# A change to a kernel

A Trainium2 kernel in raw Bass. Each change is traced through the code before it is run; then its result is given, and at the end why.

## The inputs

From the reference program:

~~~python
D_MODEL = 1024
BATCH = 1
SEQ = 512
DEPTH = 1
GRID_W = 64
CTX_LEN = 256
GLA_HEADS = 4
GLA_DK = 64
GLA_DV = 128
GLA_KEY = GLA_HEADS * GLA_DK
GLA_VAL = GLA_HEADS * GLA_DV
GLA_RANK = 16
GLA_CHUNK = 64
GATE_NORMALIZER = 16.0
POOL_WINDOWS = (2, 4, 8, 16)
POOL_GROUPS = 4
POOL_CH = 128
POOL_WIDTH = POOL_GROUPS * POOL_CH
N_BRANCHES = 2
N_EXPERTS = 16
D_EXPERT = 1024
EC_CAPACITY = 2
EPS = 1e-6
CTX_COLS = (GLA_KEY, GLA_VAL, GLA_RANK, GLA_RANK)
N_CTX_COLS = GLA_KEY + GLA_VAL + 2 * GLA_RANK
ALL_COLS = (N_CTX_COLS, GLA_KEY, GLA_VAL, POOL_WIDTH, N_BRANCHES * D_MODEL)
D_IN = N_CTX_COLS + GLA_KEY + GLA_VAL + POOL_WIDTH + N_BRANCHES * D_MODEL
DEPTH_2 = 2
HEAD_DIM = 64
ROPE_THETA = 10000.0
NORM_EPS = 1e-6
QUERY_BLOCK = 128
N_MEM = 256
SWA_HEADS = 8
SWA_KV_HEADS = 2
SWA_WINDOW = 128
NSA_HEADS = 8
NSA_KV_GROUPS = 2
NSA_CMP_BLOCK = 32
NSA_CMP_STRIDE = 16
NSA_SEL_BLOCK = 64
NSA_N_SEL = 16
NSA_WINDOW = 512
NSA_FORCE_BONUS = 1e4
MLA_HEADS = 8
N_BRANCH = 3
def setup_inputs(seed=0):
    out = dict(first_inputs(seed))
    for name, value in second_inputs(seed + 1).items():
        if name != "x":
            out[name + "_2"] = value
    return out
def setup_inputs(seed=0):
    import zlib
    import numpy as np
    out = dict(_drawn_inputs(seed))
    spreads = {}
    factors = {'ctx': 2.72,
     'c_ctx': 3.761,
     'norm1_g': 6.382,
     'norm2_g': 7.023,
     'b_decay': 6.935,
     'gla_norm_g': 8.0,
     'swa_sinks_2': 5.187,
     'nsa_pe_k_2': 8.0,
     'nsa_pe_v_2': 2.712,
     'mla_q_norm_2': 4.65,
     'mla_kv_norm_2': 2.802,
     'norm_xattn_2': 3.425}
    for name, (base, spread) in spreads.items():
        noise = np.random.default_rng([zlib.crc32(name.encode()), seed]).standard_normal(out[name].shape)
        drawn = base * np.exp(spread * noise) if base else spread * noise
        out[name] = jnp.asarray(drawn.astype(out[name].dtype))
    for name, factor in factors.items():
        out[name] = (out[name] * factor).astype(out[name].dtype)
    return out
~~~

## The kernel

This version passes the check below. Parts that the changes do not touch are left out, as marked.

~~~python
from contextlib import ExitStack
import concourse.bass as bass
from concourse import mybir
import numpy as np
F32 = mybir.dt.float32
I32 = mybir.dt.int32
U32 = mybir.dt.uint32
ALU = mybir.AluOpType
ACT = mybir.ActivationFunctionType
AX = mybir.AxisListType
P = 128
T, D, CTX, MEM = 512, 1024, 256, 256
KD, TT = D // P, T // P
# ... lines 14 to 18 left out
HEADS, HD = 8, 64
# ... lines 20 to 35 left out
def numbered(stages):
    first, n = {}, 0
    for name, count in stages:
        first[name] = n
# ... lines 40 to 47 stand in the diff
    ("rms_mix", 1), ("a_fm", 10), ("v", 4), ("ot0", 4), ("merge0", 16),
    ("kcvc", 2), ("b_fm", 12), ("cmp", 4), ("ot1", 4), ("merge1", 16),
    ("kr", 2), ("lat", 5), ("rms_q", 1), ("rms_kv", 1), ("q_fm", 16), ("k_fm", 8), ("v_mla", 4),
    ("ot2", 4), ("merge2", 16), ("out", 8),
    ("rms_x", 1), ("rms_m", 1), ("xq", 4), ("xk", 4), ("xv", 2), ("ot3", 4), ("xo", 8),
# ... lines 53 to 63 left out
    at, n = {}, 0
    for name, width in parts:
        at[name] = (n, width)
# ... lines 67 to 107 left out
    same = (r[:, None] // CHUNK) == (r[None, :] // CHUNK)
# ... lines 109 to 124 left out
def two_blocks(nc, stream, xT_d, ctxT_d, memT_d, pos_d, cst_d, cs1_d, cse_d, inv_d, pr1_d, pr2_d, out_d):
    ctx = ExitStack()
    with ctx:
        def sb(name, shape, dt=F32):
            return ctx.enter_context(nc.sbuf_tensor(name, shape, dt))
        def sem(name):
            return ctx.enter_context(nc.semaphore(name))
# ... lines 132 to 141 left out
        bank = ctx.enter_context(nc.psum_tensor("bank", [P, 8, 512], F32))
# ... lines 143 to 156 left out
        hc = carve(2048, "p (k t) -> p k t", k=KD)
# ... lines 158 to 162 left out
        vall = carve(3072, "p (m t) -> p m t", m=6)
# ... lines 164 to 170 left out
        decay = carve(48, "p (d c) -> p d c", d=4)
        gT = carve(2048, "p (m t) -> p m t", m=4)
# ... lines 173 to 175 left out
        SS = poolreg.rearrange("p (d c e) -> p d c e", d=4, c=12)
# ... lines 177 to 182 left out
        kdT = yflat[:, 0:3072].rearrange("p (m d c) -> p m d c", m=6, d=4)
# ... lines 184 to 201 left out
        cosT, sinT, cosM, sinM = [carve(T) for _ in range(4)]
        pr2 = carve(N_PR2)
        Q = carve(4096, "p (m t) -> p m t", m=8)
        K = carve(4096, "p (m t) -> p m t", m=8)
# ... lines 206 to 211 left out
        probs = carve(3 * T, "p (b n) -> p b n", b=3)
        probsT = carve(2 * T, "p (b n) -> p b n", b=2)
# ... lines 214 to 220 left out
        nmax, nbias, den, esink, rden, coef = [small[:, i, :] for i in range(6)]
        nsink = carve(8)
# ... lines 223 to 245 left out
        made1, taken1 = sem("made1"), sem("taken1")
        made2, taken2 = sem("made2"), sem("taken2")
# ... lines 248 to 261 left out
        masked = sem("masked")
        intra_done = sem("intra_done")
# ... lines 264 to 269 stand in the diff
        sel_ready, xs_taken = sem("sel_ready"), sem("xs_taken")
        gate_made, up_made, silu_made = sem("gate_made"), sem("up_made"), sem("silu_made")
# ... lines 272 to 276 left out
        scored, biased, exped, cmp_masked = sem("scored"), sem("biased"), sem("exped"), sem("cmp_masked")
# ... lines 278 to 290 left out
            def bank(self, n):
                return bank[:, BANK0 + n % BANKS, :]
            def wait_made(self, eng, n):
                eng.wait_ge(self.made_sem, self.base + n + 1)
            def wait_taken(self, eng, n):
                eng.wait_ge(self.taken_sem, self.base + n + 1)
        def units():
            out = []
            for qt in range(TT):
                for hh in range(HEADS):
                    g, t = hh // 4, hh % 4
# ... lines 302 to 308 stand in the diff
                for branch in range(3):
# ... lines 310 to 316 stand in the diff
                                     v=[vcmp[0:NCMP, :]], vc=64 * g)
                        else:
                            u.update(q=Q[r, 4 + t, P * qt:P * qt + P], k=K[r, branch - 1, 0:P * (qt + 1)],
                                     nk=P * (qt + 1), kind="causal", vc=64 * g,
                                     v=[vtok[:, j, P * branch:P * branch + P] for j in range(qt + 1)])
                        out.append(u)
            for qt in range(TT):
                for hh in range(HEADS):
                    out.append(dict(sec=2, qt=qt, h=hh, q=Q[0:MLA_D, hh, P * qt:P * qt + P],
                                    k=K[0:MLA_D, hh, 0:P * (qt + 1)], nk=P * (qt + 1), scale=MLA_D ** -0.5,
                                    kind="causal", v=[vmla[:, j, P * (hh // 2):P * (hh // 2) + P] for j in range(qt + 1)],
                                    vc=64 * (hh % 2),
                                    sink=None, gate=None, first=True, col=64 * hh, last=hh == HEADS - 1))
            for qt in range(TT):
                for hh in range(4):
                    out.append(dict(sec=3, qt=qt, h=hh, q=Q[:, hh, P * qt:P * qt + P], k=K[:, hh, 0:MEM], nk=MEM,
                                    scale=P ** -0.5, kind="full",
                                    v=[vmla[:, j, P * hh:P * hh + P] for j in range(2)], vc=0,
                                    sink=None, gate=None, first=True, col=P * hh, last=hh == 3))
# ... lines 336 to 341 left out
        N_UNITS = len(UNITS)
# ... lines 343 to 347 left out
        def _(sp):
# ... lines 349 to 357 left out
        @block.tensor
        def _(pe):
# ... lines 360 to 365 stand in the diff
                    if s == self.seen:
                        pe.wait_ge(landed[s % RING], self.rot0 * 16 + 16 * (s // RING + 1))
                        self.seen += 1
                    a = ring[:, s % RING, (self.pos % SLOT) * P:(self.pos % SLOT + n) * P]
# ... lines 370 to 375 stand in the diff
                def finish(self, tiles, slots):
# ... lines 377 to 385 left out
            W = [None]
            N = [None]
            def mm(out, lhsT, rhs, start, stop, loose=False, hold=False):
                ins = pe.matmul(out, lhsT, rhs, start=start, stop=stop, skip_group_check=loose)
                return ins
            def release():
                n = W[0].pending()
                if n:
                    pe.drain().then_inc(slot_read, n)
            def begin(n):
                if n >= BANKS:
                    N[0].wait_taken(pe, n - BANKS)
                return N[0].bank(n)
            def gemm(n, rhs, nk, width=T, m=P):
                b = begin(n)
                for k in range(nk):
                    ins = mm(b[0:m, 0:width], W[0].tile(), rhs(k), k == 0, k == nk - 1)
                ins.then_inc(N[0].made_sem, 1)
                release()
            def gemm_tok(n0, lhs, count, nk, width):
                quads = [W[0].tile(4) for _ in range(nk)]
                for m in range(count):
                    b = begin(n0 + m)
                    for k in range(nk):
                        ins = mm(b[:, 0:width], lhs(k, m), quads[k][:, 0:width], k == 0, k == nk - 1)
                    ins.then_inc(N[0].made_sem, 1)
                release()
# ... lines 413 to 423 left out
            for i in range(3):
# ... lines 425 to 430 left out
                ins.then_inc(made1, 1)
                release()
            for i in range(3):
                N[0].wait_taken(pe, n1("ada", i))
# ... lines 435 to 437 left out
                ins.then_inc(made1, 1)
            rms_sum(n1("rms_x"), 0, KD)
            rms_sum(n1("rms_c"), KD, KD, CTX)
            xh = lambda k: h[:, k, :]
# ... lines 442 to 445 left out
            def gemm2(n):
                ws = [W[0].tile() for _ in range(KD)]
                for i, (src, w) in enumerate(((xh, T), (ch, CTX))):
                    b = begin(n + i)
                    for k in range(KD):
                        ins = mm(b[:, 0:w], ws[k], src(k), k == 0, k == KD - 1)
                    ins.then_inc(made1, 1)
                release()
            gemm2(n1("k", 0))
            gemm2(n1("k", 2))
# ... lines 456 to 465 stand in the diff
                pe.wait_ge(pooled, g + 1)
                mm(b, pr1[:, pwo + P * g:pwo + P * (g + 1)], pT[:, g, :], True, True).then_inc(made1, 1)
            wuo = PR1["wup"][0]
# ... lines 469 to 492 stand in the diff
            def intra(u):
                hh, m = u // 4, u % 4
                pe.wait_ge(masked, u + 1)
                for dr in range(2):
                    ins = mm(bank[:, hh, P * m:P * (m + 1)], vall[:, 2 + m, P * hh:P * (hh + 1)], pmask[:, u % 2, dr, :],
                             m == 0 and dr == 0, False, loose=True)
# ... lines 499 to 508 left out
            for u in range(17):
                if u < 16:
# ... lines 511 to 513 left out
                    for dr in range(2):
                        d = 2 * dr + hh // 2
                        ins = mm(b[:, P * dr:P * (dr + 1)], km[r, d, P * m:P * (m + 1)], qm[r, d, P * m:P * (m + 1)],
                                 True, True, loose=True)
                    ins.then_inc(made1, 1)
                if u >= 1:
                    intra(u - 1)
            for hh in range(4):
                b = begin(n1("rms_o", hh))
                pe.wait_ge(o_squared, hh + 1)
                mm(b, c_("ones"), osq[:, hh, :], True, True).then_inc(made1, 1)
            pe.wait_ge(o_made, 4)
            def merge(name, b_no, branches, rhs, first):
# ... lines 527 to 533 left out
            N[0].wait_taken(pe, n1("merge", 31))
# ... lines 535 to 539 left out
            for m in range(TT):
                for half in range(2):
# ... lines 542 to 544 left out
                    ins.then_inc(made1, 1)
# ... lines 546 to 602 left out
            for p in range(8):
                for i, src in enumerate((slot, affT)):
                    b = begin(n1("selw", 2 * p + i))
                    mm(b, cse[0:E, so + P * p:so + P * p + P], src, True, True).then_inc(made1, 1)
            N[0].wait_taken(pe, n1("selw", 15))
            for t in range(8):
# ... lines 609 to 611 left out
                ins.then_inc(made1, 1)
            rms_sum(n1("rms_f"), 3 * KD, KD)
            with pe.Fori(0, LAYERS) as l:
# ... lines 615 to 617 left out
                ub = l * N_UNITS
                sq0 = l * SQ_LAYER + SQ_ONE
                def rope(name, n_tiles, rhs, nk, perm, raw, m=P):
                    for i, (what, j) in enumerate(rope_order(n_tiles)):
                        if what == "raw":
                            gemm(no(name, i), rhs, nk)
                        else:
                            b = begin(no(name, i))
                            N[0].wait_taken(pe, no(name, rope_order(n_tiles).index(("raw", j))))
                            mm(b[0:m, :], c_(perm)[0:m, 0:m], raw(j)[0:m], True, True).then_inc(made2, 1)
# ... lines 628 to 670 stand in the diff
                            ins.then_inc(made2, 1)
                    N[0].wait_taken(pe, no(f"ot{sec}", 3))
                def merge(b_no):
# ... lines 674 to 695 left out
                mm(b[:, 0:NCMP], p2("w2k"), cmp1[:, 0, 0:NCMP], True, True).then_inc(made2, 1)
                b = begin(no("cmp", 3))
                mm(b[0:NCMP, 0:P], cmp1[:, 1, 0:NCMP], p2("w2v"), True, True).then_inc(made2, 1)
# ... lines 699 to 704 left out
                mm(b, c_("permM"), lat[:, 5, :], True, True).then_inc(made2, 1)
# ... lines 706 to 744 left out
            for k in range(KD):
                pe.wait_ge(squared, SQ_ONE + LAYERS * SQ_LAYER + k + 1)
                mm(b, c_("ones"), sq[:, k % 2, :], k == 0, k == KD - 1).then_inc(summed, 1)
            pe.drain().then_inc(made1, 1)
        @block.scalar
        def _(act):
# ... lines 751 to 753 left out
            act.dma_start(hc, ctxT_d).then_inc(loaded, 16)
# ... lines 755 to 766 left out
            def inv_root(N, n, slot_, features, width=T):
                N.wait_made(act, n)
                act.activation(rstd[:, slot_, 0:width], N.bank(n)[:, 0:width], ACT.Ln, bias=c_("eps"),
                               scale=1.0 / features).then_inc(N.taken_sem, 1)
# ... lines 771 to 776 left out
            act.activation(c2[:, :, 0:2], p1("c2").rearrange("p (k c) -> p k c", c=2), ACT.Silu).then_inc(c2_ready, 1)
            squares(lambda k: x[:, k, :], KD, 0)
            squares(lambda k: hc[:, k, :], KD, KD, CTX)
# ... lines 780 to 789 stand in the diff
                act.drain()
                act.activation(las[:, 1, :], las[:, 1, :], ACT.Exp, scale=-1.0)
# ... lines 792 to 795 left out
                act.activation(decay[:, d, :], las[:, 0, :].rearrange("p (c t) -> p c t", c=12)[:, :, 63 if d < 2 else 0],
                               ACT.Exp, scale=s)
                act.activation(qe[:, d, :], las[:, 0, CTX:], ACT.Exp, scale=s)
# ... lines 799 to 806 stand in the diff
            N.wait_taken(act, n1("s", 15))
            for hh in range(4):
                n = n1("rms_o", hh)
# ... lines 810 to 812 left out
                act.activation(rstd[:, hh % 2, :], N.bank(n), ACT.Ln, bias=c_("eps"), scale=1.0 / DV
                               ).then_inc(taken1, 1)
                act.drain()
                act.activation(rstd[:, hh % 2, :], rstd[:, hh % 2, :], ACT.Exp, scale=-0.5).then_inc(rstd_o, 1)
# ... lines 817 to 823 left out
            N.wait_taken(act, n1("merge", 31))
# ... lines 825 to 830 left out
            act.activation(aff[:, 1, :, :], aff[:, 0, :, :], ACT.Exp).then_inc(affe, 1)
            with act.Fori(0, E // 2) as pair:
                for half in range(2):
                    act.wait_ge(gate_made, pair * 2 + (half + 1))
                    act.activation(sg[:, half, :], bank[:, half, :], ACT.Silu).then_inc(silu_made, 1)
                for half in range(2):
                    act.wait_ge(a_turned, pair * 2 + (half + 1))
                    act.activation(aT[:, 4 * half:4 * half + 4, :].rearrange("p k c -> p (k c)"),
                                   bank[:, 4 + half, :], ACT.Copy).then_inc(aT_ready, 1)
# ... lines 840 to 845 left out
            with act.Fori(0, LAYERS) as l:
                N = Numbers(LAY, made2, taken2, l * N_LAY)
                no = N.no
                ub = l * N_UNITS
# ... lines 850 to 856 stand in the diff
                            act.wait_ge(biased, ub + n + 1)
                            if s >= 3:
                                act.wait_ge(turned, ub + n - 2)
# ... lines 860 to 883 stand in the diff
                squares(lambda k: x[:, k, :], KD, sq0)
# ... lines 885 to 890 left out
                for i in range(2):
                    N.wait_made(act, no("cmp", i))
                    act.activation(cmp1[:, i, 0:NCMP], N.bank(no("cmp", i))[:, 0:NCMP], ACT.Silu
                                   ).then_inc(taken2, 1)
# ... lines 895 to 921 left out
            act.wait_ge(made1, N_ONE + 1)
            act.activation(rstd[:, 0, :], bank[:, BANK0, :], ACT.Ln, bias=c_("eps"), scale=1.0 / D)
            act.drain()
            act.activation(rstd[:, 0, :], rstd[:, 0, :], ACT.Exp, scale=-0.5).then_inc(rstd_made, 1)
# ... lines 926 to 930 left out
        def _(pool):
# ... lines 932 to 971 left out
        def _(dve):
# ... lines 973 to 975 left out
            def take(N, n, out, src=None, m=P, width=512):
                N.wait_made(dve, n)
                dve.tensor_copy(out, N.bank(n)[0:m, 0:width] if src is None else src).then_inc(N.taken_sem, 1)
# ... lines 979 to 994 left out
            for i in range(3):
                n = n1("adaT", i)
                N.wait_made(dve, n)
                dve.tensor_tensor(mods[:, 16 * i:16 * i + 16, :].rearrange("p (j q) c -> p j q c", j=4),
                                  N.bank(n).rearrange("p (q j r) -> p j q r", q=4, j=4)[:, :, :, 0:2],
                                  p1("ada_b")[:, 16 * i:16 * i + 16].rearrange("p (j q c) -> p j q c", j=4, c=1)
                                  .to_broadcast([P, 4, 4, 2]), ALU.add).then_inc(taken1, 1)
# ... lines 1002 to 1013 left out
            for g in range(4):
# ... lines 1015 to 1017 left out
                dve.tensor_copy(pu[g].rearrange("p (r c) -> p r c", r=ROWS)[:, :, 8:72],
                                N.bank(n1("pool", g)).rearrange("p (r c) -> p r c", r=ROWS)).then_inc(taken1, 1)
                dr().then_inc(pool_in, 1)
            for j in range(2):
                take(N, n1("k", 2 * j), kall[:, j, CTX:])
                take(N, n1("k", 2 * j + 1), kall[:, j, 0:CTX], width=CTX)
            take(N, n1("r"), rbuf[:, CTX:])
            take(N, n1("r", 1), rbuf[:, 0:CTX], width=CTX)
# ... lines 1026 to 1034 stand in the diff
                                  ).then_inc(taken1, 1)
            for d in range(4):
# ... lines 1037 to 1043 stand in the diff
                dr().then_inc(la_in, 1)
                dve.wait_ge(la_log, d + 1)
# ... lines 1046 to 1060 left out
                mid, last = (31, 63) if d < 2 else (32, 0)
# ... lines 1062 to 1066 left out
                pr = d % 2
                dve.tensor_tensor(kd, kd, kall[:, pr, :], ALU.mult).then_inc(kd_made, 1)
# ... lines 1069 to 1076 stand in the diff
                                    ).then_inc(taken1, 1)
            dve.memset(SS[:, :, 0, :], 0.0)
            dve.memset(rbuf, 0.0)
            dr()
            for i in range(11):
                for d_ in range(2):
                    n = n1("kv", 2 * i + d_)
# ... lines 1084 to 1096 stand in the diff
                n = n1("s", u)
                N.wait_made(dve, n)
                if u >= 2:
                    dve.wait_ge(intra_done, u - 1)
                for d_ in range(2):
# ... lines 1102 to 1105 left out
                dr().then_inc(taken1, 1)
            for hh in range(4):
                dve.wait_ge(rstd_o, hh + 1)
# ... lines 1109 to 1114 stand in the diff
                if not first:
                    dr()
# ... lines 1117 to 1121 left out
                else:
                    dve.tensor_tensor(tmp[:, :], half, N.bank(n), ALU.mult)
                    dr()
                    dve.tensor_tensor(y[:, t, :], y[:, t, :], tmp[:, :], ALU.add).then_inc(N.taken_sem, 2)
# ... lines 1126 to 1128 left out
            for t in range(8):
                n = n1("out", t)
                N.wait_made(dve, n)
                dve.scalar_tensor_tensor(out=x[:, t, :], in0=N.bank(n), scalar=mods[:, 16 + t, 0:1], in1=x[:, t, :],
                                         op0=ALU.mult, op1=ALU.add).then_inc(taken1, 1)
# ... lines 1134 to 1144 left out
            dve.tensor_tensor(aff[:, 0, :, :], lg, stat[:, 0, :].rearrange("p (m o) -> p m o", o=1)
                              .to_broadcast([P, TT, E]), ALU.subtract).then_inc(taken1, 1)
# ... lines 1147 to 1202 left out
            for p in range(8):
# ... lines 1204 to 1206 left out
                dve.tensor_scalar(tmp[:, :], N.bank(a), ce_("cidx"), None, ALU.is_equal).then_inc(taken1, 1)
                dr()
                dve.tensor_tensor(selw[:, p, :], tmp[:, :], N.bank(b), ALU.mult).then_inc(taken1, 1)
            for t in range(8):
                n = n1("scatter", t)
                N.wait_made(dve, n)
                dve.scalar_tensor_tensor(out=x[:, t, :], in0=N.bank(n), scalar=mods[:, 40 + t, 0:1], in1=x[:, t, :],
                                         op0=ALU.mult, op1=ALU.add).then_inc(taken1, 1)
# ... lines 1215 to 1226 left out
            for i, (s_, c_t, f, sg_) in enumerate(((sinT, cosT, "freq", "sign"), (sinM, cosM, "freqM", "signM"))):
# ... lines 1228 to 1241 left out
                dve.tensor_scalar(c_t, c_t, -2.0, 1.0, ALU.mult, ALU.add)
                dr()
            with dve.Fori(0, LAYERS) as l:
                N = Numbers(LAY, made2, taken2, l * N_LAY)
# ... lines 1246 to 1259 stand in the diff
                            dve.tensor_tensor(rope2, N.bank(n), sin_, ALU.mult)
                            dr()
# ... lines 1262 to 1272 stand in the diff
                                if u["kind"] == "window" and nk > P:
                                    dve.tensor_tensor(S[:, 0:P], S[:, 0:P], c_("recent"), ALU.add)
                                dr()
                            if u["kind"] == "cmp":
# ... lines 1277 to 1289 stand in the diff
                                dve.wait_ge(exped, ub + n + 1)
                                dve.scalar_tensor_tensor(out=probs[:, n % 3, 0:nk], in0=probs[:, n % 3, 0:nk], scalar=1.0,
# ... lines 1292 to 1301 stand in the diff
                                dve.tensor_tensor(den[:, c8], den[:, c8], esink[:, c8], ALU.add)
                                dr()
                            if u["kind"] == "cmp":
                                dve.tensor_scalar(den[:, c8], den[:, c8], 1e-30, None, ALU.max)
# ... lines 1306 to 1308 left out
                            if u["first"] and u["h"] == 0 and u["qt"] >= 2:
                                N.wait_made(dve, no(f"ot{sec}", u["qt"] - 2))
                            if u["gate"] is None:
                                ins = dve.tensor_scalar(dst, O, rden[:, c8], None, ALU.mult)
                            else:
                                qt_, gc = u["gate"]
                                gate = sgate[:, qt_, gc:gc + 1]
# ... lines 1316 to 1323 left out
                            if u["last"]:
                                dr().then_inc(tok_done, 1)
                dve.wait_ge(loaded_pr2, l * 16 + 16)
                dve.tensor_scalar(nsink, p2("sinks"), -1.0, None, ALU.mult)
# ... lines 1328 to 1334 stand in the diff
                dve.wait_ge(sgate_made, l + 1)
# ... lines 1336 to 1342 left out
                def blocks(i, name):
                    src = K[:, 2 + i, :]
                    win = bass.AP(tensor=src.tensor, offset=src.offset, ap=[list(src.ap[0]), [1, 32], [16, NCMP]])
                    dve.tensor_tensor(cmpb, win, p2(name).rearrange("p (j o) -> p j o", o=1)
# ... lines 1347 to 1353 stand in the diff
                take(N, no("cmp", 3), vcmp[0:NCMP, :], m=NCMP, width=P)
                attend(1)
                for t in range(8):
                    merge(N, "merge1", t, 2 * t, False, g0 + 8 + t + 1)
# ... lines 1358 to 1364 left out
                dve.tensor_tensor(lat[:, 5, :], rope1[:, 0, :], rope2, ALU.add).then_inc(taken2, 1)
# ... lines 1366 to 1381 left out
                def residual(name):
                    for t in range(8):
                        n = no(name, t)
                        N.wait_made(dve, n)
                        dve.tensor_tensor(x[:, t, :], N.bank(n), x[:, t, :], ALU.add).then_inc(taken2, 1)
# ... lines 1387 to 1413 left out
def weight_stream(w):
    stream = np.zeros((SLOTS, P, SLOT * P), np.float32)
    at = [0]
    def put(block, tiles=1):
# ... lines 1418 to 1425 left out
    def quads(m, k):
# ... lines 1427 to 1429 left out
        at[0] = slots * SLOT
    ada, win = w["ada_w"][0], w["w_in"][0]
# ... lines 1432 to 1457 left out
        for half, name in ((0, "w_gate_e"), (0, "w_up_e"), (1, "w_gate_e"), (1, "w_up_e"),
                           (0, "w_down_e"), (1, "w_down_e")):
# ... lines 1460 to 1462 left out
    for l in range(LAYERS):
# ... lines 1464 to 1469 left out
        def merge(b, name):
# ... lines 1471 to 1493 left out
        for hh in range(HEADS):
            fm(w["mla_w_q_b_2"][l], MLA_D * hh, 3, MLA_D)
        for hh in range(HEADS):
# ... lines 1497 to 1567 left out
~~~

## The check

Each version is built for the chip and then run in the instruction-level simulator with its race detector on. The run must end, and the outputs must be finite and agree with the reference within bounds. A version can fail by a data race, a semaphore race, a deadlock, NaN or inf, wrong values, a read of memory that it has not written, or a refusal by the build. The simulator fills memory that was never written with NaN and refuses most reads of bytes that still belong to an earlier tile.

## Change 1, to the kernel above

~~~diff
--- before.py
+++ after.py
@@ -40,8 +40,8 @@
         n += count
     return first, n
 ONE, N_ONE = numbered([
-    ("ada", 3), ("adaT", 3), ("rms_x", 1), ("rms_c", 1), ("pool", 4), ("k", 4), ("r", 2), ("q", 2), ("v", 6), ("g", 4),
-    ("poolw", 4), ("zk", 16), ("kv", 22), ("s", 16), ("rms_o", 4), ("merge", 32), ("out", 8),
+    ("ada", 3), ("adaT", 3), ("rms_x", 1), ("rms_c", 1), ("pool", 4), ("k", 4), ("r", 2), ("q", 2), ("v", 2),
+    ("poolw", 4), ("zk", 24), ("kv", 22), ("s", 16), ("rms_o", 4), ("merge", 32), ("out", 8),
     ("rms_2", 1), ("h2k", 8), ("logits", 1), ("affT", 1), ("slotT", 1), ("gather", 16), ("selw", 16), ("scatter", 8),
     ("rms_f", 1)])
 LAY, N_LAY = numbered([
@@ -264,6 +264,7 @@
         heads_done = sem("heads_done")
         o_squared = sem("o_squared")
         rstd_o = sem("rstd_o")
+        g_silu = sem("g_silu")
         o_made = sem("o_made")
         affx, affe = sem("affx"), sem("affe")
         aff_made, slot_made = sem("aff_made"), sem("slot_made")
@@ -302,7 +303,7 @@
                     r = slice(64 * g, 64 * g + 64)
                     k0 = max(0, qt - 1)
                     out.append(dict(sec=0, qt=qt, h=hh, q=Q[r, t, P * qt:P * qt + P], k=K[r, 0, P * k0:P * (qt + 1)],
-                                    nk=P * (qt + 1 - k0), scale=HD ** -0.5, kind="window",
+                                    nk=P * (qt + 1 - k0), scale=1.0, kind="window",
                                     v=[vtok[:, j, 0:P] for j in range(k0, qt + 1)], vc=64 * g, sink=hh,
                                     gate=None, first=True, col=64 * hh, last=hh == HEADS - 1))
             for qt in range(TT):
@@ -310,7 +311,7 @@
                     for hh in range(HEADS):
                         g, t = hh // 4, hh % 4
                         r = slice(64 * g, 64 * g + 64)
-                        u = dict(sec=1, qt=qt, h=hh, scale=HD ** -0.5, sink=None, gate=(qt, 3 * hh + branch),
+                        u = dict(sec=1, qt=qt, h=hh, scale=1.0, sink=None, gate=(qt, 3 * hh + branch),
                                  first=branch == 0, col=64 * hh, last=branch == 2 and hh == HEADS - 1)
                         if branch == 0:
                             u.update(q=Q[r, t, P * qt:P * qt + P], k=cmp1[r, 2, 0:NCMP], nk=NCMP, kind="cmp",
@@ -360,6 +361,7 @@
             class Weights:
                 def __init__(self, slots_before):
                     self.rot0, self.pos, self.seen, self.back = slots_before, 0, 0, 0
+                    self.held = False
                 def tile(self, n=1):
                     s = self.pos // SLOT
                     assert (self.pos + n - 1) // SLOT == s
@@ -370,6 +372,8 @@
                     self.pos += n
                     return a
                 def pending(self):
+                    if self.held:
+                        return 0
                     done = self.pos // SLOT - self.back
                     self.back += done
                     return done
@@ -456,10 +460,16 @@
             gemm2(n1("r"))
             gemm(n1("q", 0), xh, KD)
             gemm(n1("q", 1), xh, KD)
-            gemm_tok(n1("v"), lambda k, m: (hc[:, k, P * m:P * m + P] if m < 2 else h[:, k, P * (m - 2):P * (m - 1)]),
-                     6, KD, 512)
-            for g in range(4):
-                gemm(n1("g", g), xh, KD)
+            quads = [W[0].tile(4) for _ in range(KD)]
+            W[0].held = True
+            def values(n, m):
+                b = begin(n)
+                for k in range(KD):
+                    lhs = hc[:, k, P * m:P * m + P] if m < 2 else h[:, k, P * (m - 2):P * (m - 1)]
+                    ins = mm(b, lhs, quads[k], k == 0, k == KD - 1)
+                ins.then_inc(made1, 1)
+            values(n1("v", 0), 0)
+            values(n1("v", 1), 1)
             pwo = PR1["poolw"][0]
             for g in range(4):
                 b = begin(n1("poolw", g))
@@ -469,24 +479,30 @@
             N[0].wait_taken(pe, n1("r", 1))
             for d in range(4):
                 for i, (o, w) in enumerate(((CTX, T), (0, CTX))):
-                    b = begin(n1("zk", 4 * d + i))
+                    b = begin(n1("zk", 6 * d + i))
                     mm(b[:, 0:w], pr1[:, wuo + P * d:wuo + P * (d + 1)], rbuf[:, o:o + w], True, True
                        ).then_inc(made1, 1)
+                values(n1("zk", 6 * d + 2), 2 + d)
+                if d == 3:
+                    W[0].held = False
+                    release()
+                gemm(n1("zk", 6 * d + 3), xh, KD)
                 pe.wait_ge(kd_made, d + 1)
                 for i, (a, b_) in enumerate(((0, 4), (4, 6))):
-                    b = begin(n1("zk", 4 * d + 2 + i))
+                    b = begin(n1("zk", 6 * d + 4 + i))
                     for m in range(a, b_):
                         ins = pe.transpose(b[:, P * (m - a):P * (m - a + 1)], kd[:, P * m:P * (m + 1)], c_("ident"))
                     ins.then_inc(made1, 1)
-            N[0].wait_taken(pe, n1("zk", 15))
+            N[0].wait_taken(pe, n1("zk", 23))
             for i in range(11):
                 for dr in range(2):
                     b = begin(n1("kv", 2 * i + dr))
                     c = i if dr == 0 else (3 - i if i < 4 else 15 - i)
                     r = slice(64 * (c % 2), 64 * (c % 2) + 64)
-                    for pr in range(2):
-                        ins = mm(b[:, 256 * pr:256 * pr + 256], kdT[r, c // 2, 2 * dr + pr, :],
-                                 vall[r, c // 2, 256 * pr:256 * pr + 256], True, True, loose=True)
+                    for hh in range(4):
+                        half = slice(64 * (hh % 2), 64 * (hh % 2) + 64)
+                        ins = mm(b[half, P * (hh // 2):P * (hh // 2) + P], kdT[r, c // 2, 2 * dr + hh // 2, half],
+                                 vall[r, c // 2, P * hh:P * hh + P], True, True, loose=True)
                     ins.then_inc(made1, 1)
             pe.wait_ge(gla_ops, 4)
             pe.wait_ge(state_made, 11)
@@ -628,43 +644,43 @@
                 def attend(sec):
                     us = SECTION[sec]
                     first = us[0]["n"]
-                    for s in range(len(us) + 3):
+                    for s in range(len(us) + 4):
                         if s < len(us):
                             u = us[s]
                             n = u["n"]
-                            if s >= 2:
-                                pe.wait_ge(exped, ub + n - 1)
-                            mm(bank[:, n % 2, 0:u["nk"]], u["q"], u["k"], True, True).then_inc(scored, 1)
-                        if 1 <= s <= len(us):
-                            u = us[s - 1]
+                            if s >= 3:
+                                pe.wait_ge(exped, ub + n - 2)
+                            mm(bank[:, n % 3, 0:u["nk"]], u["q"], u["k"], True, True).then_inc(scored, 1)
+                        if 2 <= s <= len(us) + 1:
+                            u = us[s - 2]
                             n = u["n"]
                             pe.wait_ge(exped, ub + n + 1)
                             if u["kind"] == "cmp":
                                 pe.wait_ge(cmp_masked, l * N_CMPU + cmp_no[n] + 1)
-                            if s - 1 >= 2:
+                            if s - 2 >= 2:
                                 pe.wait_ge(turned_out, ub + n - 1)
                             for b in range(u["nb"]):
                                 w = min(P, u["nk"] - P * b)
-                                ins = pe.transpose(bank[0:w, 2 + n % 2, P * b:P * b + P],
+                                ins = pe.transpose(bank[0:w, 3 + n % 2, P * b:P * b + P],
                                                    probs[:, n % 3, P * b:P * b + w], c_("ident"))
                             ins.then_inc(turned, 1)
-                        if 2 <= s <= len(us) + 1:
-                            u = us[s - 2]
+                        if 3 <= s <= len(us) + 2:
+                            u = us[s - 3]
                             n = u["n"]
                             pe.wait_ge(turned_out, ub + n + 1)
-                            if s - 2 >= 2:
+                            if s - 3 >= 2:
                                 pe.wait_ge(o_taken, ub + n - 1)
                             for b in range(u["nb"]):
                                 w = min(P, u["nk"] - P * b)
-                                ins = mm(bank[:, 4 + n % 2, 0:P],
+                                ins = mm(bank[:, 5 + n % 2, 0:P],
                                          probsT[0:w, n % 2, P * b:P * b + P], u["v"][b], b == 0, b == u["nb"] - 1)
                             ins.then_inc(pv_made, 1)
-                        if s >= 3 and us[s - 3]["last"]:
-                            qt = us[s - 3]["qt"]
+                        if s >= 4 and us[s - 4]["last"]:
+                            qt = us[s - 4]["qt"]
                             n = no(f"ot{sec}", qt)
-                            if qt >= 2:
-                                N[0].wait_taken(pe, n - 2)
-                            b = bank[:, 6 + qt % 2, :]
+                            if qt >= 1:
+                                N[0].wait_taken(pe, n - 1)
+                            b = bank[:, 7, :]
                             pe.wait_ge(tok_done, l * 16 + 4 * sec + qt + 1)
                             for k in range(4):
                                 ins = pe.transpose(b[:, P * k:P * k + P], otok[:, qt % 2, P * k:P * k + P], c_("ident"))
@@ -780,10 +796,6 @@
             N.wait_taken(act, n1("adaT", 2))
             inv_root(N, n1("rms_x"), 0, D)
             inv_root(N, n1("rms_c"), 1, D, CTX)
-            N.wait_taken(act, n1("v", 5))
-            for g in range(4):
-                N.wait_made(act, n1("g", g))
-                act.activation(gT[:, g, :], N.bank(n1("g", g)), ACT.Silu).then_inc(taken1, 1)
             for d in range(4):
                 act.wait_ge(la_in, d + 1)
                 act.activation(las[:, 1, :], las[:, 0, :], ACT.Abs)
@@ -799,8 +811,11 @@
                 act.activation(qm[:, d, :], las[:, 1, CTX:], ACT.Exp, scale=s)
                 act.activation(km[:, d, :], las[:, 1, CTX:], ACT.Exp, scale=-s)
                 if d >= 1:
-                    N.wait_made(act, n1("zk", 4 * d - 1))
+                    N.wait_made(act, n1("zk", 6 * d - 1))
                 act.activation(kd, las[:, 2, :], ACT.Exp, scale=-s).then_inc(expo_out, 1)
+            for hh in range(4):
+                N.wait_taken(act, n1("zk", 6 * hh + 3))
+                act.activation(gT[:, hh, :], gT[:, hh, :], ACT.Silu).then_inc(g_silu, 1)
             for hh in range(4):
                 act.wait_ge(heads_done, hh + 1)
                 act.activation(osq[:, hh, :], bank[:, hh, :], ACT.Square).then_inc(o_squared, 1)
@@ -850,7 +865,7 @@
                 sq0 = l * SQ_LAYER + SQ_ONE
                 def attend(sec):
                     us = SECTION[sec]
-                    for s in range(len(us) + 3):
+                    for s in range(len(us) + 4):
                         if s < len(us):
                             u = us[s]
                             n = u["n"]
@@ -860,24 +875,24 @@
                             if u["sink"] is not None:
                                 act.activation(esink[:, n % 8:n % 8 + 1], p2("sinks", u["sink"]), ACT.Exp,
                                                bias=nbias[:, n % 8:n % 8 + 1])
-                            act.activation(probs[:, n % 3, 0:u["nk"]], bank[:, n % 2, 0:u["nk"]], ACT.Exp,
+                            act.activation(probs[:, n % 3, 0:u["nk"]], bank[:, n % 3, 0:u["nk"]], ACT.Exp,
                                            bias=nbias[:, n % 8:n % 8 + 1], scale=u["scale"],
                                            accum_out=den[:, n % 8:n % 8 + 1]).then_inc(exped, 1)
-                        if 1 <= s <= len(us):
-                            u = us[s - 1]
+                        if 2 <= s <= len(us) + 1:
+                            u = us[s - 2]
                             n = u["n"]
                             act.wait_ge(turned, ub + n + 1)
-                            if s - 1 >= 2:
+                            if s - 2 >= 2:
                                 act.wait_ge(pv_made, ub + n - 1)
                             w = min(P, u["nk"])
-                            act.activation(probsT[0:w, n % 2, 0:P * u["nb"]], bank[0:w, 2 + n % 2, 0:P * u["nb"]],
+                            act.activation(probsT[0:w, n % 2, 0:P * u["nb"]], bank[0:w, 3 + n % 2, 0:P * u["nb"]],
                                            ACT.Copy).then_inc(turned_out, 1)
-                        if s >= 3 and us[s - 3]["last"]:
-                            qt = us[s - 3]["qt"]
+                        if s >= 4 and us[s - 4]["last"]:
+                            qt = us[s - 4]["qt"]
                             n = no(f"ot{sec}", qt)
                             N.wait_made(act, n)
                             act.activation(OT[:, :, P * qt:P * qt + P],
-                                           bank[:, 6 + qt % 2, :].rearrange("p (k t) -> p k t", k=4), ACT.Copy
+                                           bank[:, 7, :].rearrange("p (k t) -> p k t", k=4), ACT.Copy
                                            ).then_inc(taken2, 1)
                 act.wait_ge(x_made, l * KD + KD)
                 act.dma_start(pr2, pr2_d[bass.ds(l, 1)].rearrange("a p n -> p (a n)")).then_inc(loaded_pr2, 16)
@@ -1026,9 +1041,8 @@
             for j in range(2):
                 N.wait_made(dve, n1("q", j))
                 dve.tensor_scalar(qx[:, j, :], N.bank(n1("q", j)), DKH ** -0.5, None, ALU.mult).then_inc(taken1, 1)
-            for m in range(6):
+            for m in range(2):
                 take(N, n1("v", m), vall[:, m, :])
-            N.wait_taken(dve, n1("g", 3))
             for g in range(4):
                 N.wait_made(dve, n1("poolw", g))
                 dve.tensor_scalar(mixT[:, g, :], N.bank(n1("poolw", g)), p1("pool_scale", g), None, ALU.mult
@@ -1037,7 +1051,7 @@
                 if d >= 1:
                     dve.wait_ge(expo_out, d)
                 for i, (o, w) in enumerate(((CTX, T), (0, CTX))):
-                    n = n1("zk", 4 * d + i)
+                    n = n1("zk", 6 * d + i)
                     N.wait_made(dve, n)
                     dve.tensor_scalar(las[:, 0, o:o + w], N.bank(n)[:, 0:w], p1("b_decay", d), None, ALU.add
                                       ).then_inc(taken1, 1)
@@ -1069,8 +1083,10 @@
                 dve.tensor_tensor(qe[:, d, :], qe[:, d, :], qx[:, pr, :], ALU.mult)
                 dve.tensor_tensor(qm[:, d, :], qm[:, d, :], qx[:, pr, :], ALU.mult)
                 dve.tensor_tensor(km[:, d, :], km[:, d, :], kall[:, pr, CTX:], ALU.mult).then_inc(gla_ops, 1)
+                take(N, n1("zk", 6 * d + 2), vall[:, 2 + d, :])
+                take(N, n1("zk", 6 * d + 3), gT[:, d, :])
                 for i, (a, b_) in enumerate(((0, 4), (4, 6))):
-                    n = n1("zk", 4 * d + 2 + i)
+                    n = n1("zk", 6 * d + 4 + i)
                     N.wait_made(dve, n)
                     dve.tensor_copy(kdT[:, a:b_, d, :],
                                     N.bank(n)[:, 0:P * (b_ - a)].rearrange("p (m c) -> p m c", c=P)
@@ -1084,13 +1100,9 @@
                     N.wait_made(dve, n)
                     c = i if d_ == 0 else (3 - i if i < 4 else 15 - i)
                     for pr in range(2):
-                        for half in range(2):
-                            r = slice(64 * half, 64 * half + 64)
-                            d = 2 * d_ + pr
-                            dve.scalar_tensor_tensor(
-                                out=SS[r, d, i + 1, :], in0=SS[r, d, i, :], scalar=decay[r, d, c:c + 1],
-                                in1=N.bank(n)[r, 256 * pr + P * half:256 * pr + P * half + P],
-                                op0=ALU.mult, op1=ALU.add)
+                        d = 2 * d_ + pr
+                        dve.scalar_tensor_tensor(out=SS[:, d, i + 1, :], in0=SS[:, d, i, :], scalar=decay[:, d, c:c + 1],
+                                                 in1=N.bank(n)[:, P * pr:P * pr + P], op0=ALU.mult, op1=ALU.add)
                     dr().then_inc(taken1, 1)
                 dr().then_inc(state_made, 1)
             for u in range(16):
@@ -1109,6 +1121,7 @@
                 dve.scalar_tensor_tensor(out=oT[:, hh, :], in0=bank[:, hh, :], scalar=p1("gn"), in1=rstd[:, hh % 2, :],
                                          op0=ALU.mult, op1=ALU.mult)
                 dr()
+                dve.wait_ge(g_silu, hh + 1)
                 dve.tensor_tensor(oT[:, hh, :], oT[:, hh, :], gT[:, hh, :], ALU.mult).then_inc(o_made, 1)
             def merge(N, name, t, i, first, gate_no):
                 n = N.no(name, i + 1)
@@ -1246,14 +1259,15 @@
                 no = N.no
                 ub = l * N_UNITS
                 rs = l * R_LAYER + R_ONE
-                def rope(name, n_tiles, raw, out, cos_, sin_):
+                def rope(name, n_tiles, raw, out, cos_, sin_, scaled=0):
                     order = rope_order(n_tiles)
                     for i, (what, j) in enumerate(order):
                         n = no(name, i)
                         dr()
                         N.wait_made(dve, n)
                         if what == "raw":
-                            dve.tensor_copy(raw(j), N.bank(n)).then_inc(taken2, 1)
+                            dve.tensor_scalar(raw(j), N.bank(n), HD ** -0.5 if j < scaled else 1.0, None, ALU.mult
+                                              ).then_inc(taken2, 1)
                             dr()
                             dve.tensor_tensor(rope1[:, j % 2, :], raw(j), cos_, ALU.mult)
                         else:
@@ -1262,11 +1276,11 @@
                             dve.tensor_tensor(out(j), rope1[:, j % 2, :], rope2, ALU.add).then_inc(taken2, 1)
                 def attend(sec):
                     us = SECTION[sec]
-                    for s in range(len(us) + 2):
+                    for s in range(len(us) + 3):
                         if s < len(us):
                             u = us[s]
                             n, nk, c8 = u["n"], u["nk"], slice(u["n"] % 8, u["n"] % 8 + 1)
-                            S = bank[:, n % 2, :]
+                            S = bank[:, n % 3, :]
                             dve.wait_ge(scored, ub + n + 1)
                             if u["kind"] in ("causal", "window"):
                                 dve.tensor_tensor(S[:, nk - P:nk], S[:, nk - P:nk], c_("causal"), ALU.add)
@@ -1277,13 +1291,16 @@
                                 o = NCMP * u["qt"]
                                 dve.tensor_tensor(S[:, 0:nk], S[:, 0:nk], c_("cmp_add")[:, o:o + NCMP], ALU.add)
                                 dr()
-                            dve.tensor_reduce(nmax[:, c8], S[:, 0:nk], AX.X, ALU.max, negate=True)
-                            dr()
-                            if u["sink"] is not None:
-                                dve.tensor_scalar(nbias[:, c8], nmax[:, c8], u["scale"],
-                                                  nsink[:, u["sink"]:u["sink"] + 1], ALU.mult, ALU.min
+                            if u["scale"] == 1.0 and u["sink"] is None:
+                                dve.tensor_reduce(nbias[:, c8], S[:, 0:nk], AX.X, ALU.max, negate=True
                                                   ).then_inc(biased, 1)
                             else:
+                                dve.tensor_reduce(nmax[:, c8], S[:, 0:nk], AX.X, ALU.max, negate=True)
+                                dr()
+                            if u["sink"] is not None:
+                                dve.tensor_tensor(nbias[:, c8], nmax[:, c8], nsink[:, u["sink"]:u["sink"] + 1],
+                                                  ALU.min).then_inc(biased, 1)
+                            elif u["scale"] != 1.0:
                                 dve.tensor_scalar(nbias[:, c8], nmax[:, c8], u["scale"], None, ALU.mult
                                                   ).then_inc(biased, 1)
                             if u["kind"] == "cmp":
@@ -1292,10 +1309,10 @@
                                                          in1=c_("cmp_mul")[:, o:o + NCMP], op0=ALU.mult, op1=ALU.mult)
                                 dr().then_inc(cmp_masked, 1)
                                 dve.tensor_reduce(den[:, c8], probs[:, n % 3, 0:nk], AX.X, ALU.add)
-                        if s >= 2:
-                            u = us[s - 2]
+                        if s >= 3:
+                            u = us[s - 3]
                             n, c8 = u["n"], slice(u["n"] % 8, u["n"] % 8 + 1)
-                            O = bank[:, 4 + n % 2, u["vc"]:u["vc"] + u["w"]]
+                            O = bank[:, 5 + n % 2, u["vc"]:u["vc"] + u["w"]]
                             dst = otok[:, u["qt"] % 2, u["col"]:u["col"] + u["w"]]
                             dve.wait_ge(pv_made, ub + n + 1)
                             if u["sink"] is not None:
@@ -1328,7 +1345,7 @@
                 dve.wait_ge(rstd_made, rs + 1)
                 norm(lambda k: x[:, k, :], lambda k: h[:, k, :], lambda k: p2("norm_mix", k), 0, KD, inc=h_made)
                 rope("a_fm", 5, lambda j: (Q[:, j, :] if j < 4 else K[:, 0, :]),
-                     lambda j: (Q[:, j, :] if j < 4 else K[:, 0, :]), cosT, sinT)
+                     lambda j: (Q[:, j, :] if j < 4 else K[:, 0, :]), cosT, sinT, scaled=4)
                 for m in range(TT):
                     take(N, no("v", m), vtok[:, m, :], width=408)
                 dr()
@@ -1347,7 +1364,7 @@
                                       .to_broadcast([P, 32, NCMP]), ALU.add).then_inc(blocks_made, 1)
                 blocks(0, "pek")
                 rope("b_fm", 6, lambda j: (Q[:, j, :] if j < 4 else K[:, j - 4, :]),
-                     lambda j: (Q[:, 4 + j, :] if j < 4 else K[:, j - 4, :]), cosT, sinT)
+                     lambda j: (Q[:, 4 + j, :] if j < 4 else K[:, j - 4, :]), cosT, sinT, scaled=4)
                 N.wait_made(dve, no("cmp", 0))
                 blocks(1, "pev")
                 take(N, no("cmp", 2), cmp1[:, 2, 0:NCMP], width=NCMP)
~~~

### Trace

1. Hunks in order.
- `ONE`: `v` goes from 6 to 2, `g` is dropped, `zk` goes from 16 to 24.
- New semaphore `g_silu`.
- Sections 0 and 1 get `scale=1.0`.
- `Weights.held` makes `pending()` return 0.
- PE: `values` replaces `gemm_tok`; v2..v5 and g0..g3 move into the `d` loop as `zk` 6d+2 and 6d+3; `kv` becomes four 64×64 matmuls.
- PE, ACT and DVE `attend`: scores in banks `n % 3`, transposes in 3–4, PV in 5–6, `ot` in 7, lags one step longer.
- ACT: the PSUM Silu block is removed; an in-place Silu on `gT` is added.
- DVE: takes into `vall` and `gT`, full-partition `SS` update, wait on `g_silu`, scaled `rope`, direct `nbias` reduce.

2. Do `made1` and `taken1` still count in number order? PE increments v0, v1, poolw 0..3, then 6d+0, +1, +2 (`values`), +3 (`gemm`), +4, +5. DVE takes v0, v1, poolw, 6d+0, 6d+1, then `take(... 6 * d + 2)`, `take(... 6 * d + 3)`, then the two `kdT` copies. The last number is 6·3+5 = 23, matching `wait_taken(pe, n1("zk", 23))` and the count 24. All takers in this range are now DVE, so the removed `N.wait_taken(dve, n1("g", 3))` and `N.wait_taken(act, n1("v", 5))` have no interleaving left to order. ACT still opens each trip on `la_in`.

3. Is there a cycle in the `d` loop? `BANKS` is left out. With 4 banks, trip d=1: numbers 6, 7, 8, 9 need takes of 2, 3, 4, 5, all from DVE trip 0; number 10 needs take 6 and `kd_made` 2. DVE raises `kd_made` before it waits for made 8. ACT writes `kd` after `wait_made(zk 6d-1)`, which is number 5, the last transpose of trip 0. With 2 banks number 8 needs take 6 and number 10 needs take 8, both reachable. No wait points forward.

4. Does the held ring starve? `quads` takes 8×4 = 32 tiles. While `held`, g0..g2 take 8 tiles each, so 56 tiles stay unreleased against 32 before. At `d == 3`, `release()` runs after the last `values`, with `pe.drain().then_inc(slot_read, n)`, so the quads are freed only after their last read. The stream order is still v then g, since `poolw` reads `pr1`. `RING` and `SLOT` are left out, so capacity cannot be checked.

5. Who writes `gT` and `vall` before their reads? DVE copies the bank to `gT[:, d, :]` with `then_inc(taken1)`. ACT waits `wait_taken(act, zk 6hh+3)`, numbers 3, 9, 15, 21, which are those copies. It applies Silu in place and raises `g_silu`; DVE multiplies after `wait_ge(g_silu, hh + 1)`. Number 21 is taken after ACT's last `kd` write, which precedes the Silu loop on ACT. `vall[:, 2..5]` is covered by the take of 23 before `kv` and `intra` read it. `hc` is read only for m < 2, still before the loop.

6. Does the new `kv` give the same values? Old: head 2·pr+half was read at partitions `half`, columns 256·pr+128·half, which is 128·hh. New: hh=0 writes partitions 0–63, columns 0–127 from `vall` columns 0–127; hh=1 partitions 64–127, columns 0–127 from 128–255; hh=3 partitions 64–127, columns 128–255 from 384–511, with `kdT[r, c//2, 2dr+1, 64:128]`. DVE reads `[:, P*pr:P*pr+P]`, fully written on 128 partitions. The Trainium skill, "PSUM — Partial Sum Buffer", says a starting matmul clears bits and not data, and that column tiles may share a bank while different row tiles may not. All four matmuls share the row slice `r` and none accumulates. Output start partitions 0 and 64 are legal tile positions.

7. Are the `attend` banks reused safely? For unit n at s ≥ 3:
- Score bank `n % 3`: `exped >= ub+n-2` means unit n-3 has been read by ACT, and DVE read it before `biased`.
- Bank `3 + n % 2`: `turned_out >= ub+n-1` frees unit n-2.
- Bank `5 + n % 2`: `o_taken >= ub+n-1` frees unit n-2.
- Bank 7: `wait_taken(pe, n - 1)` for qt = 1, 2, 3; ACT reads after `wait_made`.
- `probs[n % 3]`: ACT waits `turned >= ub+n-2`, unit n-3, transposed in PE step s-1.
All three engines use the same offsets. The waits before a section's first scores are left out; `wait_taken(pe, ot 3)` ends each section.

8. Can the pipeline lock? PE step s needs exp s-2 (ACT step s-2), `turned_out` s-3 (ACT step s-1), `o_taken` s-5 (DVE step s-2) and `tok_done` for s-4 (DVE step s-1). ACT step s needs `biased` s, `turned` s-2 and the `ot` of PE step s. DVE step s needs `scored` s and `pv_made` s-3, both from PE step s, which needs nothing from DVE step s. A `cmp` unit waits for `exped` s, first in ACT step s. Tail for 32 units: the last transpose is at s=33, PV at 34, DVE finish at 34 in `range(35)`, `ot` at 35 in `range(36)`. Every unit is covered.

9. Does the dropped `dr()` expose a same-engine read? It is skipped only for scale 1.0 without a sink, which is section 1. Its `causal` and `cmp` units each run a `dr()` after the mask add and before the reduce. `nbias[c8]` goes to ACT through `then_inc(biased)` on the reduce itself. The `cmp` `den` is written at step s and read at s+3, with several drains between. Column `n % 8` was last read by exp n-8, behind the `pv_made` wait of unit n-4 in the previous DVE step. Each branch raises `biased` once: sink units by the `min`, sections 2 and 3 by the `elif`.

10. Is the scale applied exactly once? `HD ** -0.5` is 0.125, exact in fp32. In `a_fm`, j < 4 are the Q tiles and j = 4 (K) gets 1.0. The permutation matmul reads `raw(j)`, so both rope terms carry the factor. In `b_fm`, the raw `Q[:, 0..3]` feeds `cmp` units and the rotated `Q[:, 4..7]` feeds causal ones, both scaled. The sink bias `min(nmax, nsink)` equals the old expression with the scale folded in. The mask constants are left out; they now act unscaled, which only deepens a negative mask. `tensor_scalar` from PSUM to SBUF on DVE has one PSUM input.

11. Weighing. The printed counts, bank indices, waits and values all close. The riskiest visible access is PE's transpose into the single bank 7, closed by `N[0].wait_taken(pe, n - 1)`, with the in-place Silu closed by `wait_taken(act, zk 6hh+3)` and `g_silu`. The open risk is a deadlock if the weight ring holds fewer than about 56 tiles, which rests on constants left out. On the printed lines the version should pass.

Verdict before the run: it passes the check (chance of passing: 73 in 100).

### Result

The version passed the check.

## Why change 1 passed

A near version failed with a data race:

~~~text
PsumBankConflict: PSUM bank conflict (core 0): PE WRITE(bank) and the earlier PE WRITE(bank) both use PSUM bank 7, partitions 0-31, and nothing orders them: the earlier instruction is PE instruction #339 and engine PE is only synchronized with PE instructions through #336. PSUM collision: two Tensor Engine matmuls from different row tiles (stationary operands at SBUF partitions 0 and 64, tiling mode 64x64) write the same PSUM bank quadrant (partitions 0-63 and 0-63) without ordering. The PE array runs different row tiles of one tiling mode concurrently; on trn2 this is NRT error 1004 (PSUM_COLLISION) at 4 or more fp32 columns per matmul and silently wrong sums at 1-2 columns.
[cut]
~~~

From that version to this one:

~~~diff
--- before.py
+++ after.py
@@ -42,5 +42,5 @@
 ONE, N_ONE = numbered([
     ("ada", 3), ("adaT", 3), ("rms_x", 1), ("rms_c", 1), ("pool", 4), ("k", 4), ("r", 2), ("q", 2), ("v", 2),
-    ("poolw", 4), ("zk", 24), ("kv", 11), ("s", 16), ("rms_o", 4), ("merge", 32), ("out", 8),
+    ("poolw", 4), ("zk", 24), ("kv", 22), ("s", 16), ("rms_o", 4), ("merge", 32), ("out", 8),
     ("rms_2", 1), ("h2k", 8), ("logits", 1), ("affT", 1), ("slotT", 1), ("gather", 16), ("selw", 16), ("scatter", 8),
     ("rms_f", 1)])
@@ -496,14 +496,13 @@
             N[0].wait_taken(pe, n1("zk", 23))
             for i in range(11):
-                b = begin(n1("kv", i))
-                for d in range(4):
-                    c = i if d < 2 else (3 - i if i < 4 else 15 - i)
+                for dr in range(2):
+                    b = begin(n1("kv", 2 * i + dr))
+                    c = i if dr == 0 else (3 - i if i < 4 else 15 - i)
                     r = slice(64 * (c % 2), 64 * (c % 2) + 64)
-                    for half in range(2):
-                        hh = 2 * (d % 2) + half
-                        ins = mm(b[64 * half:64 * half + 64, P * d:P * d + P],
-                                 kdT[r, c // 2, d, 64 * half:64 * half + 64],
+                    for hh in range(4):
+                        half = slice(64 * (hh % 2), 64 * (hh % 2) + 64)
+                        ins = mm(b[half, P * (hh // 2):P * (hh // 2) + P], kdT[r, c // 2, 2 * dr + hh // 2, half],
                                  vall[r, c // 2, P * hh:P * hh + P], True, True, loose=True)
-                ins.then_inc(made1, 1)
+                    ins.then_inc(made1, 1)
             pe.wait_ge(gla_ops, 4)
             pe.wait_ge(state_made, 11)
@@ -1097,11 +1096,13 @@
             dr()
             for i in range(11):
-                n = n1("kv", i)
-                N.wait_made(dve, n)
-                for d in range(4):
-                    c = i if d < 2 else (3 - i if i < 4 else 15 - i)
-                    dve.scalar_tensor_tensor(out=SS[:, d, i + 1, :], in0=SS[:, d, i, :], scalar=decay[:, d, c:c + 1],
-                                             in1=N.bank(n)[:, P * d:P * d + P], op0=ALU.mult, op1=ALU.add)
-                dr().then_inc(taken1, 1)
+                for d_ in range(2):
+                    n = n1("kv", 2 * i + d_)
+                    N.wait_made(dve, n)
+                    c = i if d_ == 0 else (3 - i if i < 4 else 15 - i)
+                    for pr in range(2):
+                        d = 2 * d_ + pr
+                        dve.scalar_tensor_tensor(out=SS[:, d, i + 1, :], in0=SS[:, d, i, :], scalar=decay[:, d, c:c + 1],
+                                                 in1=N.bank(n)[:, P * pr:P * pr + P], op0=ALU.mult, op1=ALU.add)
+                    dr().then_inc(taken1, 1)
                 dr().then_inc(state_made, 1)
             for u in range(16):
~~~

The tightest place is the new `kv` stage, where 64×64 matmuls with `loose=True` write one PSUM bank with no wait between them. The Trainium skill, "PSUM — Partial Sum Buffer", gives the rule: column tiles may share a bank, different row tiles may not without ordering; the message states the row-tile half of it.

The row tile comes from `r = slice(64 * (c % 2), 64 * (c % 2) + 64)`. The two directions use `c = i` and `3 - i` or `15 - i`, whose sum is odd, so on every trip one starts at partition 0 and the other at 64. `b = begin(n1("kv", 2 * i + dr))` gives each direction its own bank number, as the kernel did before the change, so the four matmuls of a bank share one `r` and differ only in `half` and columns.

The near version used `b = begin(n1("kv", i))` for all four `d`. At i = 0, d = 0, 1 had c = 0 and d = 2, 3 had c = 3: stationary operands at 0 and 64, both writing `b[0:64]` for half 0. That matches "partitions 0-63 and 0-63"; #339, the earlier write, is likely from this loop, while #336 is only the last PE instruction the engine is synchronized with, not a party to the conflict. With 128 columns per matmul the message gives error 1004 on trn2 (chip not run).

The trace in hindsight. The forecast was right. Step 6 decided it: "All four matmuls share the row slice `r`" is the condition the near version broke, though the trace did not note that the two directions always have opposite `r`, and step 11 ranked bank 7 in `attend` as riskiest instead. Steps 3 (`BANKS`), 4 (`RING`, `SLOT`), 7 (waits before a section's first scores) and 10 (mask constants) rested on left-out lines. The pass settles these for the simulator, including the 56 held tiles of step 4.

To carry over. When matmuls with fewer than 128 contraction rows are packed into one PSUM bank, compute the operand start partition of each for real loop indices. Matmuls of one tiling mode whose operands start in different row tiles need separate banks or bank quadrants, or an explicit wait or drain, while different output partitions from the same row tile may share a bank.
